# A change to a kernel

A Trainium2 kernel in raw Bass for eight cores. Each change is traced through the code before it is run; then its result is given, and at the end why.

## The inputs

From the reference program:

~~~python
D_MODEL = 2048
BATCH = 1
SEQ = 256
DEPTH = 1
HEAD_DIM = 128
MIX_WIDTH = D_MODEL
DIFF_WIDTH = MIX_WIDTH // 4
DIL_WIDTH = MIX_WIDTH - DIFF_WIDTH
N_DIL_HEADS = DIL_WIDTH // HEAD_DIM
DIL_CONFIGS = ((128, 1), (512, 4), (2048, 16))
DIL_BLOCK = 64
DIFF_QK_DIM = 64
DIFF_V_DIM = 2 * DIFF_QK_DIM
N_DIFF_HEADS = DIFF_WIDTH // DIFF_V_DIM
DIFF_QK_WIDTH = N_DIFF_HEADS * 2 * DIFF_QK_DIM
IN_WIDTH = 3 * DIL_WIDTH + 2 * DIFF_QK_WIDTH + DIFF_WIDTH
Q_BLOCK = 128
ROPE_THETA = 500000.0
ROPE_FRACTION = 4
PEER_HEADS = 8
PEER_N_KEYS = 128
PEER_N_EXPERTS = PEER_N_KEYS * PEER_N_KEYS
PEER_KEY_DIM = 256
PEER_TOPK = 16
PEER_TOKEN_BLOCK = 64
LN_EPS = 1e-5
NEG_BIG = -1e30
DEEPNORM_ALPHA = (2.0 * DEPTH) ** 0.25
DEEPNORM_BETA = (8.0 * DEPTH) ** -0.25
kernel_name = "hybrid_dilated_diffattn_peer_encoder_layer"
_drawn_inputs = setup_inputs
def setup_inputs(seed: int = 0) -> dict:
    key = jax.random.key(seed)
    ks = jax.random.split(key, 20)
    f32 = jnp.float32
    def nrm(k, shape, scale):
        return jax.random.normal(k, shape, f32) * scale
    col_scale = jnp.concatenate([
        jnp.ones((2 * DIL_WIDTH,), f32), jnp.full((DIL_WIDTH,), DEEPNORM_BETA, f32),
        jnp.ones((2 * DIFF_QK_WIDTH,), f32), jnp.full((DIFF_WIDTH,), DEEPNORM_BETA, f32)])
    return {
        "x": nrm(ks[0], (BATCH, SEQ, D_MODEL), 1.0),
        "ln_emb_g": 1.0 + nrm(ks[1], (D_MODEL,), 0.02),
        "ln_emb_b": nrm(ks[2], (D_MODEL,), 0.02),
        "w_in": nrm(ks[3], (DEPTH, D_MODEL, IN_WIDTH), D_MODEL ** -0.5) * col_scale,
        "dil_norm_g": 1.0 + nrm(ks[4], (DEPTH, HEAD_DIM), 0.02),
        "lambda_q1": nrm(ks[5], (DEPTH, DIFF_QK_DIM), 0.1),
        "lambda_k1": nrm(ks[6], (DEPTH, DIFF_QK_DIM), 0.1),
        "lambda_q2": nrm(ks[7], (DEPTH, DIFF_QK_DIM), 0.1),
        "lambda_k2": nrm(ks[8], (DEPTH, DIFF_QK_DIM), 0.1),
        "subln_g": 1.0 + nrm(ks[9], (DEPTH, DIFF_V_DIM), 0.02),
        "w_out": nrm(ks[10], (DEPTH, MIX_WIDTH, D_MODEL), MIX_WIDTH ** -0.5 * DEEPNORM_BETA),
        "ln1_g": 1.0 + nrm(ks[11], (DEPTH, D_MODEL), 0.02),
        "ln1_b": nrm(ks[12], (DEPTH, D_MODEL), 0.02),
        "peer_w_query": nrm(ks[13], (DEPTH, D_MODEL, PEER_HEADS * PEER_KEY_DIM), D_MODEL ** -0.5),
        "peer_sub_keys": nrm(ks[14], (DEPTH, PEER_HEADS, 2, PEER_N_KEYS, PEER_KEY_DIM // 2), (PEER_KEY_DIM // 2) ** -0.5),
        "peer_u": nrm(ks[15], (DEPTH, PEER_N_EXPERTS, D_MODEL), D_MODEL ** -0.5),
        "peer_v": nrm(ks[16], (DEPTH, PEER_N_EXPERTS, D_MODEL), DEEPNORM_BETA),
        "ln2_g": 1.0 + nrm(ks[17], (DEPTH, D_MODEL), 0.02),
        "ln2_b": nrm(ks[18], (DEPTH, D_MODEL), 0.02),
    }
def setup_inputs(seed=0):
    import zlib
    import numpy as np
    out = dict(_drawn_inputs(seed))
    spreads = {}
    factors = {'lambda_q1': 8.0, 'subln_g': 3.18, 'ln2_g': 2.822, 'ln2_b': 2.841}
    for name, (base, spread) in spreads.items():
        noise = np.random.default_rng([zlib.crc32(name.encode()), seed]).standard_normal(out[name].shape)
        drawn = base * np.exp(spread * noise) if base else spread * noise
        out[name] = __import__('jax').numpy.asarray(drawn.astype(out[name].dtype))
    for name, factor in factors.items():
        out[name] = (out[name] * factor).astype(out[name].dtype)
    return out
~~~

## The kernel

This version passes the check below. Parts that the changes do not touch are left out, as marked.

~~~python
import math
import numpy as np
import concourse.bass as bass
from concourse import mybir
from concourse.alu_op_type import AluOpType as ALU
F32 = mybir.dt.float32
U32 = mybir.dt.uint32
I32 = mybir.dt.int32
ACT = mybir.ActivationFunctionType
AX_X = mybir.AxisListType.X
CORES = 8
P = 128
D = 2048
S = 256
OWN = S // CORES
T = S // P
KT = D // P
N = P // OWN
W = D // N
PER = W // P
DH = 128
DIL_HEADS = 12
DIFF_HEADS = 4
HEADS = DIL_HEADS + DIFF_HEADS
GROUPS = HEADS // N
DIFF_DQ = 64
ROPE_THETA = 500000.0
HALF_DIL = DH // 4 // 2
HALF_DIFF = DIFF_DQ // 4 // 2
ROPE_W = 2 * HALF_DIL + 2 * HALF_DIFF
ROT = 2 * HALF_DIL
REST = DH - ROT
MAP_ROT, MAP_REST = ROT // 2, REST // 2
HEADS_ROT = PER * ROT
DIL_CONFIGS = ((128, 1), (512, 4), (2048, 16))
PEER_HEADS = 8
N_KEYS = 128
TOPK = 16
UNITS = PEER_HEADS // N
PICKS = UNITS * TOPK
LN_EPS = 1e-5
ALPHA = 2.0 ** 0.25
LAM_INIT = 0.8 - 0.6 * math.exp(-0.0)
LOWEST = -3.0e38
HALVES = 2
HALF_W = W // HALVES
HALF_D = D // HALVES
assert MAP_ROT == 2 * HALF_DIFF and HEADS_ROT == P and DIFF_HEADS == N and GROUPS == PER
TILES = KT
ROT_TILES = D * HEADS * ROT // (P * D)
QUERY_TILES = TILES // GROUPS
KTS = KT // QUERY_TILES
BLOCK = 32
BLOCKS = REST // BLOCK
KEY_TILES = N * BLOCKS * BLOCK // P
BATCHES = GROUPS + 1
Q0 = ROT_TILES
FRONT = ROT_TILES + QUERY_TILES
GROUP = QUERY_TILES + KEY_TILES
V0 = Q0 + GROUPS * GROUP
O0, E0 = V0 + TILES, V0 + 2 * TILES
Z_AHEAD = 3
SLOTS = 16
LEAD = 8
BUNCH = 4
C_ROPE = 0
C_ROPEQ = C_ROPE + T * ROPE_W
C_IOTA = C_ROPEQ + ROPE_W
C_CHUNK = C_IOTA + TOPK
C_GAIN = C_CHUNK + N
C_BIAS = C_GAIN + KT
C_END = C_BIAS + KT
def row_group(n, block):
    return block + (block >= n)
def rot_tile(i):
    return 2 * i
def tile_of(n, r):
    return n - (n > r)
def core_order(core):
    return (np.arange(S) + OWN * core) % S
def shape_mask(core):
    pos = core_order(core)
    q, k = pos[:OWN, None], pos[None, :]
    count = np.zeros((OWN, S), np.int64)
    for window, dilation in DIL_CONFIGS:
        near = np.abs(q // dilation - k // dilation) <= window // (2 * dilation)
        count += near & (q % dilation == k % dilation)
    return np.where(count > 0, np.log(np.maximum(count, 1)), -1e30).astype(np.float32)
def shape_constants(core):
    c = np.zeros((P, C_GAIN), np.float32)
    part = np.arange(P)
    pos = core_order(core)
# ... lines 93 to 100 left out
    c[:, C_ROPEQ:C_IOTA] = np.tile(rope[:OWN], (N, 1))
# ... lines 102 to 105 left out
    def __init__(self, eng, sem):
        self.eng, self.sem, self.n = eng, sem, 0
    def step(self, ins):
        ins.then_inc(self.sem, 1)
        self.n += 1
        return self.n
    def done(self, ins):
        self.eng.wait_ge(self.sem, self.step(ins))
def encoder_layer(nc, x, constants, log_counts, w_k_rot, w_k, w_q, w_v, w_out, w_query, head_rows, ln_gains,
                  keys_t, peer_u, peer_v, out):
    KB = 1024
    at = [16512]
    def take(name, shape, dt=F32):
        size = 4 * int(np.prod(shape[1:]))
        t = nc.alloc_sbuf_tensor_at(name, shape, dt, offset=at[0])
        at[0] += size + -size % 32
        return t
    def over(name, shape, offset, dt=F32):
        return nc.alloc_sbuf_tensor_at(name, shape, dt, offset=offset)
    cst = take("cst", [P, C_END])
    made = take("made", [P, 3, P])
    mask = take("mask", [P, S])
# ... lines 128 to 141 left out
    emb_shift = take("emb_shift", [P, 1])
    diff_bias = take("diff_bias", [P, KT])
    den = take("den", [P, BATCHES])
    rden = take("rden", [P, BATCHES])
# ... lines 146 to 149 left out
    HT = at[0]
    hT = take("hT", [P, KT, S])
    QW = at[0]
    qw = take("qw", [P, D])
    qwT_even = take("qwT_even", [P, KT, P])
    STAGE = at[0]
    qwT_odd = take("qwT_odd", [P, KT, P])
    SMALL = at[0]
    kT = take("kT", [P, GROUPS, S])
    probs = take("probs", [P, BATCHES, S])
    OWN_ROWS = at[0]
    h1T = take("h1T", [P, PER, P])
    at[0] += -at[0] % 64
    RING = at[0]
# ... lines 164 to 184 left out
    k_rope_tmp = over("k_rope_tmp", [P, 2, 2, T * DIL_HEADS * HALF_DIL], QW)
    zT = over("zT", [P, KT, PER * P], HT)
    gain_rows = over("gain_rows", [P, W], STAGE + 4 * KB)
    gains = over("gains", [P, 4, W], QW + 8 * KB)
    PICK, KEYS = HT - 16 * KB, HT - 8 * KB
# ... lines 190 to 218 left out
    FREE_SLOTS = (QW + 8 * KB - HT) // (4 * D)
    ROW_SLOTS = FREE_SLOTS + SLOTS
    ALL_TILES = E0 + TILES
    LAST_TILES = ALL_TILES - SLOTS
    rows = [over(f"rows{i}", [P, D], HT + i * 4 * D if i < FREE_SLOTS else
                 RING + (LAST_TILES + i - FREE_SLOTS) % SLOTS * 4 * D) for i in range(ROW_SLOTS)]
    bank = [nc.alloc_psum_tensor(f"bank{b}", [P, W], F32) for b in range(8)]
    ident, same, chunkT = (made[:, i, :] for i in range(3))
    sem = nc.alloc_semaphore
    x_in = [[sem(f"x_in{t}_{i}") for i in range(2)] for t in range(T)]
    const_in, mask_in, head_row_in, gain_rows_in, keys_in = (sem(n) for n in (
        "const_in", "mask_in", "head_row_in", "gain_rows_in", "keys_in"))
    placed, shaped, const_spread, const_out = (sem(n) for n in ("placed", "shaped", "const_spread", "const_out"))
    w_in = [sem(f"w_in{s}") for s in range(SLOTS)]
    w_used = sem("w_used")
    fills, map_zeros = sem("fills"), sem("map_zeros")
    emb_var, emb_root, emb_shifted = sem("emb_var"), sem("emb_root"), sem("emb_shifted")
    first_normed, second_normed, own_ready, diff_bias_done = (sem(n) for n in (
        "first_normed", "second_normed", "own_ready", "diff_bias_done"))
    h_turned, h_copied, k_used = sem("h_turned"), sem("h_copied"), sem("k_used")
    k_out_act, k_out_dve, k_roped, k_turned, k_copied = (sem("k_" + n) for n in (
        "out_act", "out_dve", "roped", "turned", "copied"))
    lam_sums, lam_exps = sem("lam_sums"), sem("lam_exps")
    q_out_act, q_out_dve, q_roped, q_rest_turned, q_rest_copied, q_rot_turned, q_rot_copied = (sem("q_" + n) for n in (
        "out_act", "out_dve", "roped", "rest_turned", "rest_copied", "rot_turned", "rot_copied"))
    qw_stepped, qw_done, qw_act, qw_dve = (sem("qw_" + n) for n in ("stepped", "done", "out_act", "out_dve"))
    qw_turned, qwT_act, qwT_dve = sem("qw_turned"), sem("qwT_copied_act"), sem("qwT_copied_dve")
    scored, maxed, exped, weighed, p_turned = (sem("att_" + n) for n in (
        "scored", "maxed", "exped", "weighed", "turned"))
    pT_act, pT_dve = sem("att_copied_act"), sem("att_copied_dve")
    z_done, z_act, z_dve = sem("z_done"), sem("z_copied_act"), sem("z_copied_dve")
    o_done = sem("o_done")
    o_squares, o_eps, o_root, o_normed, o_turned, o_copied = (sem("o_" + n) for n in (
        "squares", "eps", "root", "normed", "turned", "copied"))
    gain_spread, gain_out = sem("gain_spread"), sem("gain_out")
    residual = sem("residual")
    wide_st, wide_sum, wide_var, wide_root = (sem("wide_" + n) for n in ("stats", "sums", "var", "root"))
    h1_done, h1_turned, h1_copied = sem("h1_done"), sem("h1_turned"), sem("h1_copied")
    e_out, e_turned, e_copied, ks_done, ks_out = (sem("query_" + n) for n in (
        "out", "turned", "copied", "scored", "scores_out"))
    x_spread, x_out = sem("x_spread"), sem("x_out")
    pick_shift, pick_exp, pick_ready = sem("pick_shift"), sem("pick_exp"), sem("pick_ready")
    row_in = [sem(f"row_in{s}") for s in range(ROW_SLOTS)]
    dotted, gelued, coef_ready, row_used = sem("dotted"), sem("gelued"), sem("coef_ready"), sem("row_used")
    half_ready, half_in = sem("half_ready"), [sem(f"half_in{i}") for i in range(HALVES)]
    eps_filled, last_mean = sem("eps_filled"), sem("last_mean")
    final_done, stored = sem("final_done"), sem("stored")
    def load(eng, tile):
        if tile < FRONT:
            i, j = divmod(tile, 2)
            source = w_k_rot[i] if j == 0 else w_q[i]
        elif tile < V0:
            g, j = divmod(tile - Q0, GROUP)
            source = w_q[g * QUERY_TILES + j] if j < QUERY_TILES else w_k[g * KEY_TILES + j - QUERY_TILES]
        else:
            source = next(array[tile - first] for array, first in (
                (w_query, E0), (w_out, O0), (w_v, V0)) if tile >= first)
        return eng.dma_start(slot(tile)[:], source).then_inc(w_in[tile % SLOTS], 16)
    def slot(tile):
        return ring[tile % SLOTS]
    def wait_tile(eng, tile):
        eng.wait_ge(w_in[tile % SLOTS], 16 * (tile // SLOTS + 1))
    def wait_used(eng, tile):
        i, j = divmod(tile, 2)
        if tile < FRONT and j == 0:
            eng.wait_ge(k_used, (i + 1) * (KT // ROT_TILES))
        elif tile < FRONT:
            eng.wait_ge(w_used, i + 1)
        else:
            eng.wait_ge(w_used, tile - ROT_TILES + 1)
    def rot_weights(kt):
        i, part = divmod(kt, KT // ROT_TILES)
        return ring[rot_tile(i)][:, part * HEADS * ROT:(part + 1) * HEADS * ROT]
    def u_at(k):
        return k if k < LEAD else 2 * k - LEAD
    def v_at(k):
        return LEAD + 1 + 2 * k if k < PICKS - LEAD else PICKS + k
    def pick_at(g):
        if g < LEAD:
            return True, g
        if g < 2 * PICKS - LEAD:
            return g % 2 == 0, (g + LEAD) // 2 if g % 2 == 0 else (g - LEAD) // 2
        return False, g - PICKS
    def wait_row(eng, g):
        eng.wait_ge(row_in[g % ROW_SLOTS], 16 * (g // ROW_SLOTS + 1))
    WARM_BANK = 5
    H_BANKS = (6, 7)
    K_BANKS, KT_BANKS = (2, 3), (4, 7)
    CONST_BANKS = K_BANKS
    Q_BANKS = (1, 7)
    QW_BANKS = (0, 1, 2, 3)
    TURN_BANKS = (5, 6)
    SCORE_BANK = 4
    P_BANKS = (0, 1)
    def turn_bank(j):
        return bank[H_BANKS[j % 2]][:]
    def query_tile(g, kt):
        return rot_tile(kt // KTS) + 1 if g == 0 else Q0 + g * GROUP + kt // KTS
    def group_of(b):
        return max(b - 1, 0)
    def key_tile(b, t):
        return Q0 + group_of(b) * GROUP + QUERY_TILES + t
    def wait_weighted(eng, b):
        if b == 0:
            eng.wait_ge(qw_done, 1)
        else:
            wait_used(eng, key_tile(b, KEY_TILES - 1))
    def blocks_of(b):
        return {0: (0, 1), 1: (1, 2)}.get(b, (0, 1, 2))
    def maps_of(g):
        return 2 if g == 0 else 1
    def batches_of(g):
        return slice(0, 2) if g == 0 else slice(g + 1, g + 2)
    def query_bank(g):
        return bank[Q_BANKS[0 if g == 0 else 1]]
    def queries_seen(g):
        return 4 + 3 * g
    def rest_turn_bank(g):
        return bank[TURN_BANKS[0]][:, 0:2 * P] if g == 0 else bank[Q_BANKS[1]][:, P:2 * P]
    def rot_turn_bank(g):
        return bank[TURN_BANKS[1]][:, 0:2 * P] if g == 0 else bank[Q_BANKS[1]][:, 2 * P:3 * P]
    def score_bank(b):
        return bank[Q_BANKS[1] if b == BATCHES - 1 else SCORE_BANK][:, 0:S]
    def qwT(b):
        return qwT_odd if b % 2 else qwT_even
    def wide_turn_bank(b, c):
        return bank[TURN_BANKS[(b * N + c) % 2]][:]
    def qwT_part(b, c):
        return (qwT(b)[:, c * PER:(c + 1) * PER, :],
                wide_turn_bank(b, c).rearrange("p (k q) -> p k q", k=PER))
    def wait_qwT(eng, b, c):
        eng.wait_ge(qwT_dve if c % 2 else qwT_act, b * N // 2 + c // 2 + 1)
    ALL, FIRST, LAST = slice(0, GROUPS * P), slice(0, (GROUPS - 1) * P), slice((GROUPS - 1) * P, GROUPS * P)
    def z_bank(d):
        return bank[(2, 3, 5, 4)[d % 4]]
    O_BANKS = (0, 1, 6, 7)
    X_BANKS = (0, 2, 4, 6)
    QUERY_BANK, QUERY_T_BANK, KEY_S_BANK = (3, 4), (5, 6), (7, 1)
    V_BANKS, FILL_BANK = (2, 4), 6
    FILLED_ROWS, FILLERS = 5, 2
    DIL_SCALE, DIFF_SCALE = DH ** -0.5, DIFF_DQ ** -0.5
    def token_rows(n):
        return slice(n * OWN, (n + 1) * OWN)
    with nc.Block() as block:
# ... lines 363 to 379 left out
        def _(pool):
# ... lines 381 to 394 left out
            for g in range(2 * PICKS):
# ... lines 396 to 403 left out
                if g == 2 * PICKS - 1:
                    pool.wait_ge(half_ready, 1)
                    v_halves = peer_v.rearrange("e (h c) -> (e h) c", h=HALVES)
                    for i in range(HALVES):
                        nc.gpsimd.indirect_dma_start(
                            rows[g % ROW_SLOTS][:, i * HALF_D:(i + 1) * HALF_D], None, v_halves,
                            bass.IndirectOffsetOnAxis(half_row[:, i:i + 1], 0)).then_inc(half_in[i], 16)
                    continue
                nc.gpsimd.indirect_dma_start(
                    rows[g % ROW_SLOTS][:], None, peer_u if of_u else peer_v,
                    bass.IndirectOffsetOnAxis(pick_row[:, k:k + 1], 0)).then_inc(row_in[g % ROW_SLOTS], 16)
        @block.scalar
        def _(act):
            act.dma_start(own_mask[:], log_counts).then_inc(mask_in, 16)
            act.dma_start(head_row[:], head_rows).then_inc(head_row_in, 16)
            act.wait_ge(x_in[0][0], 16)
            act.dma_start(cst[:], constants).then_inc(const_in, 16)
            act.wait_ge(emb_shifted, 1)
            for q in range(N):
# ... lines 423 to 429 left out
            nc.scalar.copy(lamv[:], bank[CONST_BANKS[1]][:, 2 * DH:4 * DH].rearrange("p (v d) -> p v d", v=4)
                           ).then_inc(const_out, 1)
            def with_gain(to, turned, d, bias):
                return nc.scalar.activation(to, turned, ACT.Identity, bias=bias,
                                            scale=cst[:, C_GAIN + d:C_GAIN + d + 1])
            act.wait_ge(const_in, 16)
            for j in range(KT // 2):
                act.wait_ge(h_turned, j + 1)
                for kt in (2 * j, 2 * j + 1):
                    with_gain(hT[:, kt, :], turn_bank(j)[:, kt % 2 * S:(kt % 2 + 1) * S], kt,
                              cst[:, C_BIAS + kt:C_BIAS + kt + 1]).then_inc(h_copied, 1)
            act.wait_ge(h_copied, KT)
            nc.scalar.activation(own[:], hT[:, :, 0:OWN], ACT.Copy, scale=ALPHA).then_inc(own_ready, 1)
            def queries_out(g):
                wait_used(act, query_tile(g, KT - 1))
                r, queries_of = slice(0, P // 2), query_bank(g)
                if g == 0:
                    for to, first, last in ((q_rest[r, 0, 0:80], 0, 80), (q_rest[r, 1, 80:DH], 80, DH)):
                        nc.scalar.activation(to, queries_of[r, first:last], ACT.Copy, scale=DIFF_SCALE).then_inc(q_out_act, 1)
                else:
                    nc.scalar.activation(q_rest[r, 0, :], queries_of[r, 0:DH], ACT.Copy, scale=DIL_SCALE
                                         ).then_inc(q_out_act, 1)
                for n in (0, 1):
                    nc.scalar.copy(q_turned[token_rows(n), :], queries_of[token_rows(n), n * ROT:(n + 1) * ROT]
                                   ).then_inc(q_out_act, 1)
            def queries_copied(g):
                act.wait_ge(q_rest_turned, g + 1)
                nc.scalar.copy(qT_rest[:, batches_of(g), :], rest_turn_bank(g).rearrange("p (b q) -> p b q", q=P)
                               ).then_inc(q_rest_copied, 1)
            def rotated_queries_copied(g):
                act.wait_ge(q_rot_turned, g + 1)
                nc.scalar.copy(qT_rot[:, batches_of(g), :], rot_turn_bank(g).rearrange("p (b q) -> p b q", q=P)
                               ).then_inc(q_rot_copied, 1)
            def qw_out(b):
                wait_weighted(act, b)
                act.wait_ge(qw_turned, b * N)
                for c in range(0, N, 2):
                    nc.scalar.copy(qw[:, c * W:(c + 1) * W], bank[QW_BANKS[c]][:]).then_inc(qw_act, 1)
            def qwT_out(b):
                for c in range(0, N, 2):
                    act.wait_ge(qw_turned, b * N + c + 1)
                    to, turned = qwT_part(b, c)
                    nc.scalar.copy(to, turned).then_inc(qwT_act, 1)
            def exponentials(b):
                act.wait_ge(maxed, b + 1)
                nc.scalar.activation(probs[:, b, :], probs[:, b, :], ACT.Exp, bias=neg_max[:, b:b + 1], scale=-1.0,
                                     accum_out=den[:, b:b + 1]).then_inc(exped, 1)
# ... lines 477 to 492 left out
            qw_out(2)
            rotated_queries_copied(1)
            qwT_out(2)
            queries_out(2)
            queries_copied(2)
            exponentials(1)
            qw_out(3)
            rotated_queries_copied(2)
            qwT_out(3)
            queries_out(3)
            queries_copied(3)
            exponentials(2)
            qw_out(4)
            rotated_queries_copied(3)
            qwT_out(4)
            exponentials(3)
            def probs_out(part, columns):
                act.wait_ge(p_turned, part + 1)
                nc.scalar.copy(probsT[:, 0, columns], bank[P_BANKS[0]][:, columns]).then_inc(pT_act, 1)
            probs_out(0, FIRST)
            exponentials(BATCHES - 1)
            for j in range(4):
                act.dma_start(gain_rows[j * OWN:j * OWN + N, :], ln_gains[:, j]).then_inc(gain_rows_in, 16)
            probs_out(1, LAST)
            for d in range(0, KT, 2):
                act.wait_ge(z_done, d + 1)
                if d == 0:
                    act.wait_ge(diff_bias_done, 1)
                with_gain(zT[:, d, P:], z_bank(d)[:, P:], d, cst[:, C_BIAS + d:C_BIAS + d + 1]).then_inc(z_act, 1)
                with_gain(zT[:, d, 0:P], z_bank(d)[:, 0:P], d, diff_bias[:, d:d + 1]).then_inc(z_act, 1)
            for i, b in enumerate(O_BANKS):
                act.wait_ge(o_done, i + 1)
                nc.scalar.activation(square[:, i, :], bank[b][:, 0:DH], ACT.Square, accum_out=sumsq[:, i:i + 1]
                                     ).then_inc(o_squares, 1)
            act.wait_ge(o_turned, 1)
            nc.scalar.copy(mixT[:], bank[0][:].rearrange("p (i q) -> p i q", i=PER)).then_inc(o_copied, 1)
            for j in range(4):
                act.wait_ge(gain_spread, j + 1)
                if j == 2:
                    nc.scalar.activation(gains[:, j, :], bank[2 + j][:], ACT.Copy, scale=-0.5).then_inc(gain_out, 1)
                else:
                    nc.scalar.copy(gains[:, j, :], bank[2 + j][:]).then_inc(gain_out, 1)
            act.wait_ge(h1_turned, 1)
            nc.scalar.copy(h1T[:], bank[2][:].rearrange("p (i q) -> p i q", i=PER)).then_inc(h1_copied, 1)
            for u in range(UNITS):
                wait_used(act, E0 + (u + 1) * KT // UNITS - 1)
                nc.scalar.copy(query[:, 2 * u:2 * u + 2, :], bank[QUERY_BANK[u]][:, 0:2 * P].rearrange(
                    "p (c e) -> p c e", c=2)).then_inc(e_out, 1)
                act.wait_ge(e_turned, u + 1)
                nc.scalar.copy(queryT[:, 2 * u:2 * u + 2, :], bank[QUERY_T_BANK[u]][:, 0:2 * P].rearrange(
                    "p (c q) -> p c q", c=2)).then_inc(e_copied, 1)
                act.wait_ge(ks_done, u + 1)
                nc.scalar.copy(key_s[:, u, :, :], bank[KEY_S_BANK[u]][:, 0:2 * N_KEYS].rearrange(
# ... lines 546 to 566 left out
        def _(dve):
# ... lines 568 to 574 left out
            def half_stats(t, i):
                dve.wait_ge(x_in[t][i], 16)
                for q in (2 * i, 2 * i + 1):
                    n = step_of(nc.vector.bn_stats(emb_stats[:, t, q, :], h[:, t, q * 512:(q + 1) * 512]))
                return n
            def variance(t, n):
                dve.wait_ge(chain.sem, n)
                done(nc.vector.bn_aggr(meanvar[:, t, :], emb_stats[:, t, :, :]))
                nc.vector.tensor_scalar(rstd[:, t, 0:1], meanvar[:, t, 1:2], LN_EPS, None, ALU.add).then_inc(emb_var, 1)
            half_stats(0, 0)
            variance(0, half_stats(0, 1))
# ... lines 586 to 595 left out
            def rotation(x1, x2, cos, sin, tmp1, tmp2, last=None):
                def sines():
                    step_of(nc.vector.tensor_tensor(tmp1, x1, sin, ALU.mult))
                    done(nc.vector.tensor_tensor(tmp2, x2, sin, ALU.mult))
                def cosines():
                    step_of(nc.vector.tensor_tensor(x1, x1, cos, ALU.mult))
                    done(nc.vector.tensor_tensor(x2, x2, cos, ALU.mult))
                def sums():
                    step_of(nc.vector.tensor_tensor(x1, x1, tmp2, ALU.subtract))
                    ins = nc.vector.tensor_tensor(x2, x2, tmp1, ALU.add)
                    if last is None:
                        step_of(ins)
                    else:
                        ins.then_inc(last, 1)
                return [sines, cosines, sums]
            def key_rotation(first, heads, width, half, tab, tmp):
                v = k_rows[:, :, first:first + heads * width].rearrange("p t (a w) -> p t a w", w=width)
                tabs = cst[:, C_ROPE:C_ROPEQ].rearrange("p (t w) -> p t w", t=T)
                shape = [P, T, heads, half]
                cos, sin = (tabs[:, :, tab + c * half:tab + (c + 1) * half].unsqueeze(2).broadcast_to(shape)
                            for c in range(2))
                tmps = [tmp[:, c, 0:T * heads * half].rearrange("p (t a w) -> p t a w", t=T, a=heads)
                        for c in range(2)]
                return rotation(v[:, :, :, 0:half], v[:, :, :, half:2 * half], cos, sin, *tmps, k_roped)
# ... lines 620 to 632 left out
            def query_rotation(g):
# ... lines 634 to 636 left out
                shape = [P, maps, half]
                cos, sin = (cst[:, C_ROPEQ + tab + k * half:C_ROPEQ + tab + (k + 1) * half].unsqueeze(1)
                            .broadcast_to(shape) for k in range(2))
                tmp = [q_rope_tmp[:, k, :].rearrange("p (a w) -> p a w", a=maps) for k in range(2)]
# ... lines 641 to 645 left out
                for m in range(maps):
                    part = slice(m * width, (m + 1) * width)
                    shape = [P, N, width]
                    nc.vector.scalar_tensor_tensor(
                        q_rot[:, m, :, part], q_turned[:, part].unsqueeze(1).broadcast_to(shape),
                        DIFF_SCALE if g == 0 else DIL_SCALE,
                        cst[:, C_CHUNK:C_CHUNK + N].unsqueeze(2).broadcast_to(shape), ALU.mult, ALU.mult
                        ).then_inc(q_roped, 1)
            def qw_out(b):
                wait_weighted(dve, b)
                dve.wait_ge(qw_turned, b * N)
                for c in range(1, N, 2):
                    nc.vector.tensor_copy(qw[:, c * W:(c + 1) * W], bank[QW_BANKS[c]][:]).then_inc(qw_dve, 1)
            def qwT_out(b):
                for c in range(1, N, 2):
                    dve.wait_ge(qw_turned, b * N + c + 1)
                    to, turned = qwT_part(b, c)
                    nc.vector.tensor_copy(to, turned).then_inc(qwT_dve, 1)
            def maxima(b):
                dve.wait_ge(scored, b + 1)
                if group_of(b) > 0:
                    nc.vector.tensor_tensor_reduce(probs[:, b, :], score_bank(b), mask[:], -1.0, -LOWEST,
                                                   ALU.add, ALU.min, neg_max[:, b:b + 1]).then_inc(maxed, 1)
                else:
                    done(nc.vector.tensor_scalar(probs[:, b, :], score_bank(b), -1.0, None, ALU.mult))
                    nc.vector.tensor_reduce(neg_max[:, b:b + 1], probs[:, b, :], AX_X, ALU.min).then_inc(maxed, 1)
            def weigh(b):
                dve.wait_ge(exped, b + 1)
                done(nc.vector.reciprocal(rden[:, b:b + 1], den[:, b:b + 1]))
                if b == 1:
                    done(nc.vector.tensor_tensor(rden[:, b:b + 1], rden[:, b:b + 1], lams[:, 5:6], ALU.mult))
                    dve.wait_ge(weighed, b)
                    nc.vector.scalar_tensor_tensor(probs[:, b, :], probs[:, b, :], rden[:, b:b + 1], probs[:, b - 1, :],
                                                   ALU.mult, ALU.add).then_inc(weighed, 1)
                else:
                    nc.vector.tensor_scalar(probs[:, b, :], probs[:, b, :], rden[:, b:b + 1], None, ALU.mult
                                            ).then_inc(weighed, 1)
            def lambda_sums():
                dve.wait_ge(const_out, 3)
                for m in range(2):
                    done(nc.vector.tensor_tensor(lamv[:, 2 * m, :], lamv[:, 2 * m, :], lamv[:, 2 * m + 1, :], ALU.mult))
                    nc.vector.tensor_reduce(lams[:, m:m + 1], lamv[:, 2 * m, :], AX_X, ALU.add).then_inc(lam_sums, 1)
                step_of(nc.vector.tensor_scalar(gain_h[:, 1, :], gain_h[:, 1, :], 1.0 - LAM_INIT, None, ALU.mult))
            def lambda_difference():
                dve.wait_ge(lam_exps, 1)
                done(nc.vector.tensor_tensor(lams[:, 4:5], lams[:, 3:4], lams[:, 2:3], ALU.subtract))
                done(nc.vector.tensor_scalar(lams[:, 5:6], lams[:, 4:5], LAM_INIT, None, ALU.subtract))
                done(nc.vector.tensor_scalar(lams[:, 6:7], lams[:, 5:6], 1.0, None, ALU.add))
                nc.vector.tensor_scalar(diff_bias[:], cst[:, C_BIAS:C_BIAS + KT], lams[:, 6:7], None, ALU.mult
                                        ).then_inc(diff_bias_done, 1)
            dve.wait_ge(map_zeros, 2)
            queries_out(0)
# ... lines 698 to 721 left out
            qw_out(2)
            qwT_out(2)
            queries_out(2)
            maxima(1)
            query_rotation(2)
            weigh(1)
            qw_out(3)
            qwT_out(3)
            queries_out(3)
            maxima(2)
            query_rotation(3)
            weigh(2)
            qw_out(4)
            qwT_out(4)
            maxima(3)
            weigh(3)
            def probs_out(part, columns):
                dve.wait_ge(p_turned, part + 1)
                nc.vector.tensor_copy(probsT[:, 1, columns], bank[P_BANKS[1]][:, columns]).then_inc(pT_dve, 1)
            probs_out(0, FIRST)
            maxima(BATCHES - 1)
            weigh(BATCHES - 1)
            probs_out(1, LAST)
            for d in range(1, KT, 2):
                dve.wait_ge(z_done, d + 1)
                if d == 1:
                    dve.wait_ge(diff_bias_done, 1)
                for c, bias in ((slice(P, GROUPS * P), cst[:, C_BIAS + d:C_BIAS + d + 1]),
                                (slice(0, P), diff_bias[:, d:d + 1])):
                    nc.vector.tensor_scalar(zT[:, d, c], z_bank(d)[:, c], cst[:, C_GAIN + d:C_GAIN + d + 1], bias,
                                            ALU.mult, ALU.add).then_inc(z_dve, 1)
            dve.wait_ge(o_squares, PER)
            nc.vector.tensor_scalar(rms[:, 0, :], sumsq[:], 1.0 / DH, LN_EPS, ALU.mult, ALU.add).then_inc(o_eps, 1)
            dve.wait_ge(o_root, 1)
            for i, b in enumerate(O_BANKS):
                nc.vector.scalar_tensor_tensor(mixed[:, i, :], bank[b][:, 0:DH], rms[:, 1, i:i + 1],
                                               gain_h[:, 1 if i == 0 else 0, :], ALU.mult, ALU.mult).then_inc(o_normed, 1)
            def first_norm(source, sums):
                done(nc.vector.bn_stats(wide_stats[:], source[:]))
                nc.vector.tensor_tensor(wide_spread[:], wide_stats[:].unsqueeze(1).broadcast_to([P, N, 6]),
                                        cst[:, C_CHUNK:C_CHUNK + N].unsqueeze(2).broadcast_to([P, N, 6]), ALU.mult
                                        ).then_inc(wide_st, 1)
                dve.wait_ge(wide_sum, 1)
                done(nc.vector.bn_aggr(meanvar[:, 0, :], sums.rearrange("p (n s) -> p n s", n=N)))
                nc.vector.tensor_scalar(rstd[:, 0, 0:1], meanvar[:, 0, 1:2], LN_EPS, None, ALU.add).then_inc(wide_var, 1)
                dve.wait_ge(gain_out, 4)
                done(nc.vector.scalar_tensor_tensor(h1[:], source[:], meanvar[:, 0, 0:1], gains[:, 0, :],
                                                    ALU.subtract, ALU.mult))
                dve.wait_ge(wide_root, 1)
                nc.vector.scalar_tensor_tensor(h1[:], h1[:], rstd[:, 0, 1:2], gains[:, 1, :],
                                               ALU.mult, ALU.add).then_inc(h1_done, 1)
            def last_norm(sums):
                halves = [slice(i * HALF_W, (i + 1) * HALF_W) for i in range(HALVES)]
# ... lines 775 to 779 left out
                nc.vector.tensor_tensor(last_spread[:], last_stats[:].rearrange("p h s -> p (h s)").unsqueeze(1)
                                        .broadcast_to(shape),
                                        cst[:, C_CHUNK:C_CHUNK + N].unsqueeze(2).broadcast_to(shape), ALU.mult
                                        ).then_inc(wide_st, 1)
                dve.wait_ge(wide_sum, 2)
                nc.vector.bn_aggr(meanvar[:, 0, :], sums.rearrange("p (n s) -> p n s", n=HALVES * N)).then_inc(last_mean, 1)
                dve.wait_ge(last_mean, 1)
                step_of(nc.vector.tensor_scalar(rstd[:, 0, 0:1], meanvar[:, 0, 1:2], LN_EPS, None, ALU.add))
                for c, b in zip(halves, V_BANKS):
                    step_of(nc.vector.scalar_tensor_tensor(final[:, c], bank[b][:, 0:HALF_W], meanvar[:, 0, 0:1],
# ... lines 790 to 796 left out
                for c in halves:
                    nc.vector.scalar_tensor_tensor(final[:, c], final[:, c], root[:, 3:4], gains[:, 3, c],
                                                   ALU.mult, ALU.add).then_inc(final_done, 1)
            wait_used(dve, O0 + KT - 1)
            first_norm(bank[1], bank[0][:, 0:N * 6])
            for u in range(UNITS):
# ... lines 803 to 817 left out
                done(nc.vector.tensor_tensor(cand[:, u], tv[:, 0, :].unsqueeze(2).broadcast_to([P, TOPK, TOPK]),
                                             tv[:, 1, :].unsqueeze(1).broadcast_to([P, TOPK, TOPK]), ALU.add))
                for c in range(2):
                    n = step_of(nc.vector.max_index(ti[:, c, 8:16], tv[:, c, 8:16], sv[:, c, :]))
# ... lines 822 to 833 left out
                done(nc.vector.tensor_tensor(
                    pick_eq[:], cst[:, C_IOTA:C_IOTA + TOPK].unsqueeze(1).unsqueeze(1).broadcast_to(shape),
                    pick_ijf[:, u].unsqueeze(3).broadcast_to(shape), ALU.is_equal))
                done(nc.vector.tensor_tensor(pick_eq[:], pick_eq[:], top_if[:, u].unsqueeze(2).broadcast_to(shape),
                                             ALU.mult))
                done(nc.vector.tensor_reduce(pick_n[:, u], pick_eq[:], AX_X, ALU.add))
                done(nc.vector.scalar_tensor_tensor(pick_id[:, u], pick_n[:, u, 0, :], float(N_KEYS), pick_n[:, u, 1, :],
                                                    ALU.mult, ALU.add))
                nc.vector.tensor_copy(pick_row[:, k], pick_id[:, u]).then_inc(pick_ready, 1)
                nc.vector.tensor_tensor(gate_e[:, k], pv, pv[:, 0:1].broadcast_to([P, TOPK]), ALU.subtract
# ... lines 844 to 849 left out
            def coefficients(i):
                k = slice(i * BUNCH, (i + 1) * BUNCH)
                dve.wait_ge(gelued, i + 1)
                done(nc.vector.tensor_tensor(coef[:, k], acts[:, k], gate[:, k], ALU.mult))
                shape = [P, BUNCH, OWN]
                nc.vector.tensor_tensor(spread_coef[:, k, :], same[:, 0:OWN].unsqueeze(1).broadcast_to(shape),
                                        coef[:, k].unsqueeze(2).broadcast_to(shape), ALU.mult).then_inc(coef_ready, 1)
            nc.vector.tensor_scalar(final[:], h1[:], ALPHA, None, ALU.mult).then_inc(residual, 1)
            dve.wait_ge(x_out, N)
            for k in range(PICKS):
                wait_row(dve, u_at(k))
                u_rows = rows[u_at(k) % ROW_SLOTS]
                nc.vector.tensor_tensor_reduce(u_rows[:], u_rows[:], x_rep[:], 1.0, 0.0, ALU.mult, ALU.add,
                                               pre[:, k:k + 1]).then_inc(dotted, 1)
                if k >= BUNCH and k % BUNCH == 1:
                    coefficients(k // BUNCH - 1)
                if k == TOPK + 2:
                    nc.vector.memset(eps[:], LN_EPS).then_inc(eps_filled, 1)
                    for i in range(HALVES):
                        n = step_of(nc.vector.tensor_scalar(half_id[:, i:i + 1], pick_id[:, UNITS - 1, TOPK - 1:TOPK],
                                                            float(HALVES), float(i), ALU.mult, ALU.add))
                    dve.wait_ge(chain.sem, n)
                    nc.vector.tensor_copy(half_row[:], half_id[:]).then_inc(half_ready, 1)
# ... lines 873 to 875 left out
        def _(pe):
            def tiles_of_32(out_bank, stationary, tile, start, stop):
                for n in range(N):
                    ins = nc.tensor.matmul(out_bank[n * OWN:(n + 1) * OWN, :], stationary,
                                           tile[:, n * W:(n + 1) * W], start=start, stop=stop)
                return ins
            def turn_wide(out_bank, src):
                for i in range(PER):
                    ins = nc.tensor.transpose(out_bank[:, i * P:(i + 1) * P], src[:, i * P:(i + 1) * P], ident)
                return ins
# ... lines 886 to 895 left out
            def turn_h(j):
                pe.wait_ge(first_normed, j // 2 + 1)
                pe.wait_ge(second_normed, j + 1)
                if j >= len(H_BANKS):
                    pe.wait_ge(h_copied, 2 * (j - len(H_BANKS) + 1))
                for k in range(2):
                    kt = 2 * j + k
                    for t in range(T):
                        ins = nc.tensor.transpose(turn_bank(j)[:, k * S + t * P:k * S + (t + 1) * P],
                                                  h[:, t, kt * P:(kt + 1) * P], ident)
                ins.then_inc(h_turned, 1)
            def rotated_keys(j):
                if j == 0:
                    pe.wait_ge(const_out, 3)
                for k in range(2):
                    kt = 2 * j + k
                    wait_tile(pe, rot_tile(kt // (KT // ROT_TILES)))
                    for t, b in enumerate(K_BANKS):
                        ins = nc.tensor.matmul(bank[b][:], hT[:, kt, t * P:(t + 1) * P], rot_weights(kt),
                                               start=(kt == 0), stop=(kt == KT - 1))
                    ins.then_inc(k_used, 1)
            def queries(g, first, last):
                for kt in range(first, last):
                    if kt % KTS == 0:
                        wait_tile(pe, query_tile(g, kt))
                    for n in range(N):
                        c = (kt % KTS * N + n) * DH
                        ins = nc.tensor.matmul(query_bank(g)[n * OWN:(n + 1) * OWN, 0:DH], hT[:, kt, 0:OWN],
                                               slot(query_tile(g, kt))[:, c:c + DH], start=(kt == 0), stop=(kt == KT - 1))
                    if kt % KTS == KTS - 1:
                        ins.then_inc(w_used, 1)
# ... lines 927 to 936 left out
            def turn_queries(g):
                pe.wait_ge(q_out_act, queries_seen(g))
                pe.wait_ge(q_out_dve, queries_seen(g))
                for m in range(maps_of(g)):
                    ins = nc.tensor.transpose(rest_turn_bank(g)[:, m * P:(m + 1) * P], q_rest[:, m, :], ident)
                ins.then_inc(q_rest_turned, 1)
            def turn_rotated_queries(g):
                pe.wait_ge(q_roped, g + 2)
                if g == 0:
                    wait_qwT(pe, 0, N - 1)
                for m in range(maps_of(g)):
                    ins = nc.tensor.transpose(rot_turn_bank(g)[:, m * P:(m + 1) * P],
                                              q_rot[:, m].rearrange("p n w -> p (n w)"), ident)
                ins.then_inc(q_rot_turned, 1)
            turn_queries(0)
            def turn_keys():
                pe.wait_ge(k_roped, 2)
                for n in range(N):
                    for t in range(T):
                        c = n % 2 * S + t * P
                        ins = nc.tensor.transpose(bank[KT_BANKS[n // 2]][:, c:c + P],
                                                  k_rows[:, t, n * HEADS_ROT:(n + 1) * HEADS_ROT], ident)
                    if n % 2 == 1:
                        ins.then_inc(k_turned, 1)
            def weights_of_queries(b, between=None):
# ... lines 962 to 971 left out
                for step in range(N):
                    if step > 0:
                        pe.wait_ge(qw_stepped, b * (N - 1) + step)
                    for r in range(N):
                        rows_r, c = slice(r * BLOCK, (r + 1) * BLOCK), (r - step) % N
                        for n in range(N):
                            if r not in [row_group(n, block) for block in blocks_of(b)]:
                                continue
                            first = left[n, c] == len(blocks_of(b))
                            left[n, c] -= 1
# ... lines 982 to 994 left out
            def turn_weights(b, c):
                pe.wait_ge(qw_dve if c % 2 else qw_act, b * N // 2 + c // 2 + 1)
                if b * N + c >= 2:
                    wait_qwT(pe, *divmod(b * N + c - 2, N))
                if b == 1 and c == 1:
                    pe.wait_ge(q_rot_copied, 1)
                turn_wide(wide_turn_bank(b, c), qw[:, c * W:(c + 1) * W]).then_inc(qw_turned, 1)
# ... lines 1002 to 1019 left out
            def turn_probs(g):
                pe.wait_ge(weighed, g + 2)
                for k in range(T):
                    ins = nc.tensor.transpose(bank[P_BANKS[k]][:, g * P:(g + 1) * P], probs[:, g + 1, k * P:(k + 1) * P],
                                              ident)
                return ins
            def turn_first_probs(kt):
                if kt == KT // 2:
                    for g in range(GROUPS - 1):
                        ins = turn_probs(g)
                    ins.then_inc(p_turned, 1)
# ... lines 1031 to 1035 left out
            def scores_of(b):
                return lambda step: scores(b, first=step, last=step + 1)
            def beside(b):
                g, turns, products = b + 1, (4, 7, 9, 12), (3, 5, 8, 10)
                def step(kt):
                    if kt == 3:
                        turn_rotated_queries(b)
                    if kt in turns:
                        turn_weights(b + 1, turns.index(kt))
                    if kt in products:
                        i = products.index(kt)
                        if i == 0 and g > 1:
                            pe.wait_ge(q_rot_copied, g)
                        queries(g, i * KTS, (i + 1) * KTS)
                    if kt == KT - 1:
                        turn_queries(g)
                return step
            STEPS = N - 1
            scores(0, beside(0))
            weights_of_queries(2, scores_of(1))
            scores(1, beside(1), first=STEPS)
            weights_of_queries(3, scores_of(2))
            scores(2, beside(2), first=STEPS)
            weights_of_queries(4, scores_of(3))
            turn_rotated_queries(3)
            scores(3, lambda kt: turn_weights(4, (kt - 5) // 3) if kt in (5, 8, 11, 14) else None, first=STEPS)
            scores(4, turn_first_probs)
            def weigh_tokens(d, columns):
                for k in range(T):
                    ins = nc.tensor.matmul(z_bank(d)[:, columns], h[:, k, d * P:(d + 1) * P], probsT[:, k, columns],
                                           start=(k == 0), stop=(k == T - 1))
                return ins
            pe.wait_ge(pT_act, 1)
            pe.wait_ge(pT_dve, 1)
            weigh_tokens(0, FIRST)
            turn_probs(GROUPS - 1).then_inc(p_turned, 1)
            for d in range(1, Z_AHEAD):
                weigh_tokens(d, FIRST)
            pe.wait_ge(pT_act, 2)
            pe.wait_ge(pT_dve, 2)
            def whole_z(d):
                if d >= 4:
                    pe.wait_ge(z_act if d % 2 == 0 else z_dve, 2 * (d // 2 - 1))
                weigh_tokens(d, LAST if d < Z_AHEAD else ALL).then_inc(z_done, 1)
            def values(kt):
                wait_tile(pe, V0 + kt)
                pe.wait_ge(z_act if kt % 2 == 0 else z_dve, 2 * (kt // 2 + 1))
                for i, b in enumerate(O_BANKS):
                    for n in range(N):
                        c = (i * N + n) * DH
                        ins = nc.tensor.matmul(bank[b][n * OWN:(n + 1) * OWN, 0:DH],
                                               zT[:, kt, i * P + n * OWN:i * P + (n + 1) * OWN],
                                               slot(V0 + kt)[:, c:c + DH], start=(kt == 0), stop=(kt == KT - 1))
                    if kt == KT - 1:
                        ins.then_inc(o_done, 1)
                if kt < KT - 1:
                    ins.then_inc(w_used, 1)
            BEHIND = 1
            for d in range(KT + BEHIND):
                if d < KT:
                    whole_z(d)
                if d >= BEHIND:
                    values(d - BEHIND)
            def spread_gains(which):
                for j in which:
                    rows_j = slice(j * OWN, j * OWN + N)
                    nc.tensor.matmul(bank[2 + j][:], chunkT[rows_j, :], gain_rows[rows_j, :], start=True, stop=True
                                     ).then_inc(gain_spread, 1)
            pe.wait_ge(gain_rows_in, 64)
            pe.wait_ge(z_act, KT)
            pe.wait_ge(z_dve, KT)
            spread_gains((0, 1))
            for i in range(PER):
                pe.wait_ge(o_normed, i + 1)
                ins = nc.tensor.transpose(bank[0][:, i * P:(i + 1) * P], mixed[:, i, :], ident)
                if i == 0:
                    ins.then_inc(w_used, 1)
            ins.then_inc(o_turned, 1)
            spread_gains((2,))
            pe.wait_ge(own_ready, 1)
            for kt in range(KT):
                n, i = divmod(kt, PER)
                nc.tensor.matmul(bank[1][n * OWN:(n + 1) * OWN, i * P:(i + 1) * P], own[:, kt, :], ident,
                                 start=(i == 0), stop=False)
            spread_gains((3,))
            pe.wait_ge(o_copied, 1)
            for kt in range(KT):
                i, n = divmod(kt, N)
                wait_tile(pe, O0 + kt)
                tiles_of_32(bank[1], mixT[:, i, n * OWN:(n + 1) * OWN], slot(O0 + kt), False, kt == KT - 1
                            ).then_inc(w_used, 1)
            def sum_stats(which, out_ap, spread):
                pe.wait_ge(wide_st, which + 1)
                nc.tensor.matmul(out_ap, same, spread[:].rearrange("p n s -> p (n s)"), start=True, stop=True
                                 ).then_inc(wide_sum, 1)
# ... lines 1131 to 1134 left out
            def spread_tokens(parts):
                for n in parts:
                    r = slice(n * OWN, (n + 1) * OWN)
                    nc.tensor.matmul(bank[X_BANKS[n]][:], same[r, :], h1[r, :], start=True, stop=True).then_inc(x_spread, 1)
# ... lines 1139 to 1175 left out
            def weigh_half(k, i):
                for n in range(N):
                    c = i * HALF_D + n * HALF_W
                    ins = nc.tensor.matmul(bank[V_BANKS[i]][n * OWN:(n + 1) * OWN, 0:HALF_W], spread_coef[:, k, :],
                                           rows[v_at(k) % ROW_SLOTS][:, c:c + HALF_W], start=False, stop=k == PICKS - 1)
                return ins
# ... lines 1182 to 1195 left out
def kernel(x, ln_emb_g, ln_emb_b, w_in, dil_norm_g, lambda_q1, lambda_k1, lambda_q2, lambda_k2, subln_g, w_out,
# ... lines 1197 to 1202 left out
    def tiles(m):
        return a(np.asarray(m).reshape(TILES, P, D))
    def by_rotation(dil_part, diff_part):
        dil_part = dil_part.reshape(D, DIL_HEADS, DH)
        diff_part = diff_part.reshape(D, DIFF_HEADS, 2, DIFF_DQ)
        rot = np.concatenate([diff_part[..., :MAP_ROT].reshape(D, DIFF_HEADS, ROT), dil_part[:, :, :ROT]], axis=1)
        rest = np.concatenate([diff_part[..., MAP_ROT:].reshape(D, DIFF_HEADS, REST), dil_part[:, :, ROT:]], axis=1)
        return rot.reshape(D, GROUPS, N, ROT), rest.reshape(D, GROUPS, N, BLOCKS, BLOCK)
# ... lines 1211 to 1242 left out
    args = [nc.dram_tensor(n, in_maps[0][n].shape, F32, kind="ExternalInput").ap() for n in order]
    args.append(nc.dram_tensor("wide_out", (P, W), F32, kind="ExternalOutput").ap())
# ... lines 1245 to 1249 left out
~~~

## The check

Each version is built for the chip and then run in the instruction-level simulator with its race detector on. The run must end, and the outputs must be finite and agree with the reference within bounds. A version can fail by a data race, a semaphore race, a deadlock, NaN or inf, wrong values, a read of memory that it has not written, or a refusal by the build. The simulator fills memory that was never written with NaN and refuses most reads of bytes that still belong to an earlier tile.

## Change 1, to the kernel above

~~~diff
--- before.py
+++ after.py
@@ -59,7 +59,7 @@
 GROUP = QUERY_TILES + KEY_TILES
 V0 = Q0 + GROUPS * GROUP
 O0, E0 = V0 + TILES, V0 + 2 * TILES
-Z_AHEAD = 3
+Z_AHEAD = 2
 SLOTS = 16
 LEAD = 8
 BUNCH = 4
@@ -516,9 +516,10 @@
             probs_out(1, LAST)
             for d in range(0, KT, 2):
                 act.wait_ge(z_done, d + 1)
+                with_gain(zT[:, d, P:], z_bank(d)[:, P:], d, cst[:, C_BIAS + d:C_BIAS + d + 1]).then_inc(z_act, 1)
                 if d == 0:
                     act.wait_ge(diff_bias_done, 1)
-                with_gain(zT[:, d, P:], z_bank(d)[:, P:], d, cst[:, C_BIAS + d:C_BIAS + d + 1]).then_inc(z_act, 1)
+                    continue
                 with_gain(zT[:, d, 0:P], z_bank(d)[:, 0:P], d, diff_bias[:, d:d + 1]).then_inc(z_act, 1)
             for i, b in enumerate(O_BANKS):
                 act.wait_ge(o_done, i + 1)
@@ -742,10 +743,12 @@
             maxima(BATCHES - 1)
             weigh(BATCHES - 1)
             probs_out(1, LAST)
+            dve.wait_ge(z_done, 1)
+            dve.wait_ge(diff_bias_done, 1)
+            nc.vector.tensor_scalar(zT[:, 0, 0:P], z_bank(0)[:, 0:P], cst[:, C_GAIN:C_GAIN + 1], diff_bias[:, 0:1],
+                                    ALU.mult, ALU.add).then_inc(z_dve, 1)
             for d in range(1, KT, 2):
                 dve.wait_ge(z_done, d + 1)
-                if d == 1:
-                    dve.wait_ge(diff_bias_done, 1)
                 for c, bias in ((slice(P, GROUPS * P), cst[:, C_BIAS + d:C_BIAS + d + 1]),
                                 (slice(0, P), diff_bias[:, d:d + 1])):
                     nc.vector.tensor_scalar(zT[:, d, c], z_bank(d)[:, c], cst[:, C_GAIN + d:C_GAIN + d + 1], bias,
@@ -1073,13 +1076,20 @@
                 weigh_tokens(d, FIRST)
             pe.wait_ge(pT_act, 2)
             pe.wait_ge(pT_dve, 2)
+            def wait_z(d):
+                if d % 2:
+                    pe.wait_ge(z_dve, d + 2)
+                else:
+                    pe.wait_ge(z_act, d + 1)
+                    if d == 0:
+                        pe.wait_ge(z_dve, 1)
             def whole_z(d):
                 if d >= 4:
-                    pe.wait_ge(z_act if d % 2 == 0 else z_dve, 2 * (d // 2 - 1))
+                    wait_z(d - 4)
                 weigh_tokens(d, LAST if d < Z_AHEAD else ALL).then_inc(z_done, 1)
             def values(kt):
                 wait_tile(pe, V0 + kt)
-                pe.wait_ge(z_act if kt % 2 == 0 else z_dve, 2 * (kt // 2 + 1))
+                wait_z(kt)
                 for i, b in enumerate(O_BANKS):
                     for n in range(N):
                         c = (i * N + n) * DH
@@ -1102,8 +1112,8 @@
                     nc.tensor.matmul(bank[2 + j][:], chunkT[rows_j, :], gain_rows[rows_j, :], start=True, stop=True
                                      ).then_inc(gain_spread, 1)
             pe.wait_ge(gain_rows_in, 64)
-            pe.wait_ge(z_act, KT)
-            pe.wait_ge(z_dve, KT)
+            pe.wait_ge(z_act, KT - 1)
+            pe.wait_ge(z_dve, KT + 1)
             spread_gains((0, 1))
             for i in range(PER):
                 pe.wait_ge(o_normed, i + 1)
~~~

### Trace

1. The hunks, in diff order.
   - `Z_AHEAD` goes from 3 to 2. It sets how many z banks get their FIRST columns before `probs_out(1, LAST)` is awaited, and which trips use LAST.
   - ACT, d=0: the copy of `z_bank(0)[:, P:]` moves ahead of the `diff_bias_done` wait, and the copy of columns 0:P is skipped by `continue`.
   - DVE: new waits on `z_done` 1 and `diff_bias_done` 1, then a `tensor_scalar` from `z_bank(0)[:, 0:P]` to `zT[:, 0, 0:P]` that increments `z_dve`. The d==1 wait on `diff_bias_done` goes.
   - PE: new `wait_z(d)`, used in `whole_z` and in `values`.
   - PE: the final waits before `spread_gains((0, 1))` become `z_act` KT-1 and `z_dve` KT+1.

2. `Z_AHEAD` = 2. `weigh_tokens(0, FIRST)` writes bank 2 columns 0:384, then comes `turn_probs(GROUPS - 1)`, then `weigh_tokens(1, FIRST)` writes bank 3. After `pT_act` 2 and `pT_dve` 2, `whole_z(0)` and `whole_z(1)` write columns 384:512, and `whole_z(2)` now uses ALL on bank 5. Each column set is a closed two-matmul group with start at k=0. In bank 2 the LAST group's start clears the bits of the whole bank but not the data, and FIRST is already complete, so its sums stand. d=2 and d=3 are whole groups, and `whole_z(15)` is as before. Every column of every d is written exactly once.

3. Does bank 5's later first use harm anything? Its z write only moves later on PE's in-order stream, so its predecessors are at least as finished as before. The rest of that region is unchanged.

4. `z_act` count. ACT adds 1 at d=0 (`with_gain(zT[:, d, P:], ...)`) and 2 at each of d=2,4,...,14. After even d the value is d+1: 1 at d=0, 3 at d=2, 9 at d=8, 15 at d=14. `wait_z` for even d asks d+1, and the final wait asks KT-1 = 15. These agree.

5. `z_dve` count. DVE adds 1 for the new instruction, then 2 per odd d. After d=1 it is 3, after d=7 it is 9, after d=15 it is 17. `wait_z` for odd d asks d+2, giving 3, 9 and 17; the final wait asks KT+1 = 17. For d=0, `wait_z` also asks `z_dve` 1, which only the new DVE instruction can supply because it is DVE's first increment. The Trainium skill gives VectorE as strict FIFO, so no other increment can stand in.

6. Bank reuse. `whole_z(4)` overwrites bank 2 and calls `wait_z(0)`: `z_act` 1 and `z_dve` 1, so both halves have been read. `whole_z(5)` waits `z_dve` 3 for bank 3. `whole_z(6)` waits `z_act` 3 for bank 5, and `whole_z(15)` waits for d=11, `z_dve` 13. All reuse is covered.

7. `values(0)` reads all of `zT[:, 0, :]`. Columns P: come from ACT under `z_act` 1, and columns 0:P from DVE under `z_dve` 1; both are awaited. `values(1)` needs `z_dve` 3 and `values(15)` needs 17. No unwritten bytes are read.

8. Can the new waits deadlock? DVE waits on `z_done` 1 after its own `probs_out(1, LAST)`. PE's `whole_z(0)` needs `pT_act` 2 and `pT_dve` 2, and ACT's part two comes before its z loop. `diff_bias_done` is raised by DVE itself in `lambda_difference`, earlier on the queue, with no dependence on z. `whole_z(4)` waits for DVE's new instruction, which needs only `z_done` 1. There is no cycle.

9. Is the new operand legal? DVE reads one PSUM tensor, fp32, and writes SBUF fp32; the two pointer scalars are `cst[:, C_GAIN:C_GAIN + 1]` and `diff_bias[:, 0:1]`, both fp32. The formula, gain times z plus the diff bias, is what ACT computed. `zT` overlays hT, but PE has finished its scores before `z_done` 1. ACT's `own` copy out of hT precedes ACT's `exped` increments on its FIFO queue, and DVE waited on those. That write is ordered.

10. ACT's `diff_bias_done` wait still stands at d=0, ahead of the first remaining `diff_bias` use at d=2. DVE's new wait stands before its own d=0 and d=1 uses. Moving ACT's P: copy ahead of the wait is safe by value, since its bias is `cst`.

11. Which engines touch bank 2 after `z_done` 1? ACT runs `act.wait_ge(z_done, d + 1)` with d=0, then immediately reads `bank[2][:, P:]`, 384 columns on all 128 partitions. DVE runs `dve.wait_ge(z_done, 1)`, then reads `bank[2][:, 0:P]`, 128 columns on all 128 partitions. Is either ordered behind the other? Between them DVE waits only on `diff_bias_done`, its own old increment. ACT raises `z_act` after its read, but DVE never waits on `z_act`; ACT never waits on `z_dve`. Nothing orders the two reads.

12. Do disjoint columns excuse it? The Trainium skill's PSUM page says any two different engines on one bank × quadrant at once collide, ScalarE read against VectorE read included, even at disjoint columns, and that the collision brings an error and mostly wrong data. Both accesses here cover all four quadrants of bank 2.

13. Does timing separate them? Both engines have already copied their LAST columns, because PE needs `pT_act` 2 and `pT_dve` 2 before `whole_z(0)`. ACT's four `dma_start` calls stand before its `probs_out(1, LAST)`, so they are issued by then. Both are thus parked on the same `z_done` 1 and released by one increment, and the reads overlap almost fully. Previously bank 2 at d=0 was read by ACT alone and bank 3 by DVE alone; the printed code also splits ACT and DVE by bank in `probs_out`, `qw_out` and `qwT_out`.

14. Other pairs: DVE's d=1 reads bank 3 while ACT's d=2 reads bank 5, so these are distinct. PE at d=4 rewrites bank 2 only after both reads. The single place left is bank 2 at d=0.

15. Weighing. Counts, values, bank reuse and liveness all close. The omitted lines do not reach this stretch of ACT and DVE. The one fault is the unordered ACT and DVE read of bank 2, released together by `z_done` 1, so the forecast is a PSUM bank conflict reported as a data race. The residual doubt is whether the detector treats two reads of one bank as a conflict.

Verdict before the run: it fails with a data race (chance of passing: 12 in 100).

### Result

The version failed with a data race.

~~~text
PsumBankConflict: PSUM bank conflict (core 0): DVE READ(bank2) and the earlier Activation READ(bank2) both use PSUM bank 2, partitions 0-31, and nothing orders them: the earlier instruction is Activation instruction #82 and engine DVE is only synchronized with Activation instructions through #81.
Prior Instruction I-736 : ACT Activation wait:S[z_done]>=1 out=[dt.float32@zT_116_set+128:[[8192, 128], [1, 384]]] in=[dt.float32@bank2_set+128:[[512, 128], [1, 384]], dt.float32@cst_49_set+180:[[196, 128], [1, 1]], dt.float32@cst_49_set+164:[[196, 128], [1, 1]], 0] func=ActivationFunctionType.Identity  update:S[z_copied_act]++1
Current Instruction I-1055 : DVE TensorScalarPtr wait:S[diff_bias_done]>=1 out=[dt.float32@zT_116_set:[[8192, 128], [1, 128]]] in=[dt.float32@bank2_set:[[512, 128], [1, 128]], dt.float32@cst_49_set+164:[[196, 128], [1, 1]], dt.float32@diff_bias_67_set:[[16, 128], [1, 1]]] op0=AluOpType.mult reverse0=False op1=AluOpType.add reverse1=False apply_transpose=False is_tensor_scalar_addr=False is_scalar_tensor_tensor=False is_tensor_tensor_scan=False negate_second_output=False  update:S[z_copied_dve]++1
~~~

## Trying a fix

Steps 11 to 13 found it: ACT instruction #82, I-736, reads bank2 columns 128 to 511; DVE's I-1055 reads columns 0 to 127, synchronized only through #81. The repair can put DVE's read behind ACT's. Its `z_act` increment serves, keeping the split.

~~~diff
--- before.py
+++ after.py
@@ -745,4 +745,5 @@
             probs_out(1, LAST)
             dve.wait_ge(z_done, 1)
+            dve.wait_ge(z_act, 1)
             dve.wait_ge(diff_bias_done, 1)
             nc.vector.tensor_scalar(zT[:, 0, 0:P], z_bank(0)[:, 0:P], cst[:, C_GAIN:C_GAIN + 1], diff_bias[:, 0:1],
~~~

ACT's first `z_act` increment fires when its bank 2 read completes, so DVE's read now follows it. ACT needs only `z_done` 1 there, and nothing from DVE's z loop, so no cycle arises. No increment is added, so the counts of `wait_z` and the final waits still hold. The remaining risk is a second fault over hT's old bytes or a later bank, hidden until now; the trace gives no sign of one. Chance of passing: 92 in 100.

The patched version passed the check.

The run confirms that the added wait removes the reported conflict and that no other fault shows under the check; the patched version was not run on a chip. This cures the fault: the split of d=0 stays, and the two reads of bank 2 can no longer overlap. `dve.wait_ge(z_done, 1)` is now implied by `dve.wait_ge(z_act, 1)`. No other printed place needs the same repair.

## Why change 1 failed

The rule is on the Trainium skill's PSUM page: two engines on one bank and quadrant must be ordered, reads against reads and disjoint columns included. Before the change the parity of d protected these lines, with ACT alone on banks 2 and 5 and DVE alone on banks 3 and 4.

A chip would be harmed where the two reads overlap in time: the page measured `PSUM_COLLISION` and mostly wrong data for such overlapping reads. The overlap here is likely, since one increment releases both; it was not run on a chip.

The trace in hindsight. The forecast was right and by the true cause. Step 11 decided it, by finding no wait between the ACT and DVE reads; step 12 supplied the rule for disjoint columns and read against read. Steps 4 and 5 hold on a recount, and the patched version leaves their counts as they are. Step 8's "earlier on the queue" rests on the call of `lambda_difference`, which lies in left-out lines, and step 13's "overlap almost fully" is an estimate. The first result settles the doubt in step 15: the detector does report two reads of one bank.

To carry over. When two engines use one PSUM bank in the same 32-partition quadrant, as in an evacuation split between ScalarE and VectorE, check that a semaphore orders the two accesses, even if both only read and their columns are disjoint. Accesses to different quadrants of a bank do not collide.
